# A change to a kernel

A Trainium2 kernel in raw Bass. Each change is traced through the code before it is run; then its result is given, and at the end why.

## The inputs

From the reference program:

~~~python
D_MODEL = 1024
BATCH = 1
SEQ = 1024
DEPTH = 2
N_HEADS_A = 8
HEAD_DIM = 64
WIDTH_A = N_HEADS_A * HEAD_DIM
N_IDX_HEADS = 8
IDX_DIM = 32
TOPK_MAX = 256
Q_BLOCK = 128
IDX_SCALE = (N_IDX_HEADS ** -0.5) * (IDX_DIM ** -0.5)
N_GROUPS_B = 8
GROUP_DIM_B = 64
WIDTH_B = N_GROUPS_B * GROUP_DIM_B
CHUNK = 128
IN_SPLITS = (WIDTH_A, HEAD_DIM, HEAD_DIM, N_IDX_HEADS * IDX_DIM, IDX_DIM, N_IDX_HEADS, WIDTH_B, WIDTH_B)
IN_WIDTH = WIDTH_A + 2 * HEAD_DIM + N_IDX_HEADS * IDX_DIM + IDX_DIM + N_IDX_HEADS + 2 * WIDTH_B
CONV_WIDTH = 31
D_FF = 4 * D_MODEL
ROPE_THETA = 10000.0
EPS = 1e-6
N_EVEN = (DEPTH + 1) // 2
N_ODD = DEPTH // 2
kernel_name = "hybrid_dsa_gmlp_conformer_block"
_drawn_inputs = setup_inputs
def setup_inputs(seed: int = 0) -> dict:
    key = jax.random.key(seed)
    ks = jax.random.split(key, 24)
    f32 = jnp.float32
    nrm = lambda k, shape, scale: jax.random.normal(k, shape, f32) * scale
    gain = lambda k, shape: 1.0 + 0.05 * jax.random.normal(k, shape, f32)
    x = jax.random.normal(ks[0], (BATCH, SEQ, D_MODEL), f32)
    offs = jax.random.randint(ks[1], (BATCH, 1), 0, 1024, dtype=jnp.int32)
    positions = (offs + jnp.arange(SEQ, dtype=jnp.int32)[None, :]).astype(jnp.int32)
    return {
        "x": x,
        "positions": positions,
        "ev_g_norm": gain(ks[2], (N_EVEN, D_MODEL)),
        "ev_w_in": nrm(ks[3], (N_EVEN, D_MODEL, IN_WIDTH), D_MODEL ** -0.5),
        "ev_g_q": gain(ks[4], (N_EVEN, HEAD_DIM)),
        "ev_g_k": gain(ks[5], (N_EVEN, HEAD_DIM)),
        "ev_g_kidx": gain(ks[6], (N_EVEN, IDX_DIM)),
        "ev_g_vb": gain(ks[7], (N_EVEN, WIDTH_B)),
        "ev_w_s": nrm(ks[8], (N_EVEN, N_GROUPS_B, CHUNK, CHUNK), 0.5 * CHUNK ** -0.5),
        "ev_b_s": 1.0 + nrm(ks[9], (N_EVEN, N_GROUPS_B, CHUNK), 0.05),
        "ev_w_out": nrm(ks[10], (N_EVEN, WIDTH_A + WIDTH_B, D_MODEL), (WIDTH_A + WIDTH_B) ** -0.5),
        "od_g_norm": gain(ks[11], (N_ODD, D_MODEL)),
        "od_w_pw1": nrm(ks[12], (N_ODD, D_MODEL, 2 * D_MODEL), D_MODEL ** -0.5),
        "od_w_dw": nrm(ks[13], (N_ODD, CONV_WIDTH, D_MODEL), CONV_WIDTH ** -0.5),
        "od_b_dw": nrm(ks[14], (N_ODD, D_MODEL), 0.01),
        "od_g_conv": gain(ks[15], (N_ODD, D_MODEL)),
        "od_w_pw2": nrm(ks[16], (N_ODD, D_MODEL, D_MODEL), D_MODEL ** -0.5),
        "ff_g_norm": gain(ks[17], (DEPTH, D_MODEL)),
        "ff_w1": nrm(ks[18], (DEPTH, D_MODEL, D_FF), D_MODEL ** -0.5),
        "ff_w2": nrm(ks[19], (DEPTH, D_FF, D_MODEL), 0.5 * D_FF ** -0.5),
    }
def setup_inputs(seed=0):
    import zlib
    import numpy as np
    out = dict(_drawn_inputs(seed))
    spreads = {}
    factors = {'ev_g_q': 8.0,
     'ev_g_k': 8.0,
     'ev_g_kidx': 5.064,
     'ev_g_vb': 7.143,
     'od_b_dw': 6.855,
     'ev_b_s': 4.107,
     'od_g_norm': 3.249,
     'od_g_conv': 3.043}
    for name, (base, spread) in spreads.items():
        noise = np.random.default_rng([zlib.crc32(name.encode()), seed]).standard_normal(out[name].shape)
        drawn = base * np.exp(spread * noise) if base else spread * noise
        out[name] = __import__('jax').numpy.asarray(drawn.astype(out[name].dtype))
    for name, factor in factors.items():
        out[name] = (out[name] * factor).astype(out[name].dtype)
    return out
~~~

## The kernel

This version passes the check below. Parts that the changes do not touch are left out, as marked.

~~~python
from contextlib import ExitStack
import numpy as np
import concourse.bass as bass
from concourse import mybir
ALU = mybir.AluOpType
ACT = mybir.ActivationFunctionType
F32 = mybir.dt.float32
F32R = mybir.dt.float32r
I32 = mybir.dt.int32
AX_X = mybir.AxisListType.X
P = 128
SEQ = 1024
D = 1024
KT = D // P
HALF = 512
HT = HALF // P
HEADS, HD = 8, 64
# ... lines 18 to 20 left out
GROUPS, GD = 8, 64
# ... lines 22 to 25 left out
KH = HD // 2 + ID // 2
C0 = 424
CHUNK_COLS = [C0, 512, 512, 512]
KV, QC, UC, VC = range(4)
NSTEP = 32
NEG = -1e30
TAKEN = -3e38
# ... lines 33 to 38 stand in the diff
          ("pw2", 0, PW2, 8), ("ff1", 0, FF1, 64), ("pw2", 1, PW2, 8), ("ff1", 1, FF1, 64)]
FIRST = {}
_n = 0
for _name, _half, _block, _count in STAGES:
    FIRST[_name, _half] = _n
# ... lines 44 to 53 stand in the diff
assert sum(TOPK_PLAN.values()) + len(TOPK_BESIDE) == LEFT_OUT
TOPK_ALONE = (30, 31)
# ... lines 56 to 69 stand in the diff
    found = [(k, 0, "k", t) for (at, k), t in KEYS_TURN.items() if at == s]
    found += [(k, 1, "qi", t) for (at, k), t in QI_TURN.items() if at == s]
    found += [(KT - 1 - (plan - 1 - n) * KT // plan, 2, "logit", first + n) for n in range(plan)]
    return sorted(found, key=lambda e: e[:2])
def planned_logits(s):
    return [n for _, _, kind, n in events(s) if kind == "logit"]
def transposition_groups():
    groups = []
    for s in range(NSTEP):
        for _, _, kind, t in events(s):
            if kind != "logit":
# ... lines 81 to 95 stand in the diff
CATS = [n for key, n in TR.items() if key[0] == "cat"]
LOGITS = [0, 0, 0]
for _t in range(2, 8):
    LOGITS.append(LOGITS[-1] + IH * ((_t + 4) // 4))
# ... lines 100 to 116 left out
def flat(buf, part, k):
    return buf[:, k, :] if part is None else buf[:, part, k, :]
def build(nc, x_t, positions, inv_freq, weights, gains, g_head, g_vb, w_s, b_s, w_dw, out_t):
    with ExitStack() as ctx:
        base = (nc.sbuf_base + 31) // 32 * 32
        def put(name, at, shape, dt=F32):
            size = int(np.prod(shape[1:])) * 4
            return nc.alloc_sbuf_tensor_at(name, shape, dt, offset=base + at), at + size
        KB = 1024
# ... lines 126 to 128 left out
        raw, _ = put("raw", 96 * KB, [P, 2, KT, P])
# ... lines 130 to 142 left out
        for half in range(2):
            odd_k, at_ki = put(f"odd_k_stack{half}", 126 * KB + half * 8 * KB, [P, 4, HD], F32R)
            odd_ki, _ = put(f"odd_ki_stack{half}", at_ki, [P, 3, ID], F32R)
            odd_stacks.append((odd_k, odd_ki))
        gh, a = put("gh", a, [P, HD + 2 * KH])
# ... lines 148 to 152 left out
        q_tok, _ = put("q_tok", 120 * KB, [P, 8, HEADS, HD])
        x_in, _ = put("x_in", 120 * KB, [P, KT, HALF])
        s_buf, a = put("s_buf", 0, [P, 2, SEQ])
        p_buf, a = put("p_buf", a, [P, 2, SEQ])
        pt_buf, a = put("pt_buf", a, [P, 2, SEQ])
        q_t0, a = put("q_t0", a, [P, HEADS, P], F32R)
        q_stack, a = put("q_stack", a, [P, HEADS, 2, HD], F32R)
        assert a <= 32 * KB
        k_t, a = put("k_t", 136 * KB, [P, SEQ], F32R)
        k_lo_t, a = put("k_lo_t", a, [P, SEQ], F32R)
        v_tok, a = put("v_tok", a, [P, 8, HD])
        score = [None, None]
        for t in range(2, 8):
            s, a = put(f"score{t}", a, [P, P * (t + 1)])
            score.append(s)
        early, _ = put("early", a, [P, 2, KT, P])
# ... lines 169 to 175 left out
        ones, a = put("ones", a, [P, P])
        tri, a = put("tri", a, [P, P])
        gain, a = put("gain", a, [P, 6, KT])
        wdw, a = put("wdw", a, [P, KT, CONV])
        small, a = put("small", a, [P, 176])
        at_sums = a
        sq_sum, a = put("sq_sum", a, [P, HALF])
        sq_ring, a = put("sq_ring", a, [P, 2, HALF])
        again = a
        qi_t0, a = put("qi_t0", again, [P, IH, P], F32R)
        qi_t1, _ = put("qi_t1", at_sums, [P, IH, P], F32R)
        qi_t = [qi_t0, qi_t1]
        qi_stack, a = put("qi_stack", a, [P, IH, 3, ID], F32R)
        ki_t, a = put("ki_t", a, [P, SEQ], F32R)
# ... lines 190 to 195 left out
        mask2, _ = put("mask2", a, [P, 3 * P])
# ... lines 197 to 208 left out
        def yflat(k, at):
            return y_buf[:, k, bass.ds(at, HALF)]
        def gflat(g, k):
            return gain[:, g, bass.ds(k, 1)]
        psum = nc.alloc_psum_tensor("psum", [P, 8, HALF], F32)
        pos_f = small[:, 0:8]
        r_tok = small[:, 8:16]
# ... lines 216 to 222 stand in the diff
        r_k = pool_var[:, 4:8].rearrange("p (a b) -> p a b", a=2)
        r_v = pool_var[:, 8:10]
        w_idx = [small[:, 80 + 8 * n:88 + 8 * n] for n in range(4)]
        r_q = small[:, 112:176].rearrange("p (t h) -> p t h", t=8)
        x_slot = [[x_in[:, k] for k in range(KT)],
# ... lines 228 to 233 left out
        early_in = [sem("early_in0"), sem("early_in1")]
# ... lines 235 to 242 left out
        landed = [sem("landed0"), sem("landed1")]
        hi_up = sem("hi_up")
        first_lo = sem("first_lo")
        second_lo = sem("second_lo")
        lo_up = sem("lo_up")
# ... lines 248 to 250 left out
        prep_sum = sem("prep_sum")
# ... lines 252 to 260 left out
        tr_up = sem("tr_up")
# ... lines 262 to 269 left out
        qk_masked = sem("qk_masked")
        tri_made = sem("tri_made")
        exp_up = sem("exp_up")
        pv_up = sem("pv_up")
# ... lines 274 to 306 left out
                   ("pw1", 1): (hid_buf, None), ("pw2", 0): (h_buf, hid_buf), ("ff1", 0): (hid_buf, h_buf),
                   ("pw2", 1): (hid_buf, h_buf), ("ff1", 1): (h_buf, hid_buf)}
        def name_of(stage, half):
# ... lines 310 to 319 stand in the diff
            def unit(w, block_index, slot):
                sp.wait_ge(lo_up, w - 1)
                sp.dma_start(raw[:, slot], weights[block_index]).then_inc(landed[slot], 16)
            def x_tile(half, k):
                if half and k == 0:
                    sp.wait_ge(prep_lo, KT)
                    sp.wait_ge(prep_sq, KT)
                sp.dma_start(x_slot[half][k], x_t[k, :, half * HALF:(half + 1) * HALF]).then_inc(x_in_full[k], 16)
            sp.dma_start(raw[:, 0], weights[0]).then_inc(landed[0], 16)
            sp.dma_start(raw[:, 1], weights[1]).then_inc(landed[1], 16)
            x_tile(0, 0)
            for w in range(2, 4):
                sp.dma_start(early[:, w - 2], weights[w]).then_inc(early_in[w - 2], 16)
            for k in range(1, KT):
                x_tile(0, k)
            sp.dma_start(inv_f[:], inv_freq).then_inc(rope_in, 16)
# ... lines 336 to 350 stand in the diff
                for r in range(2):
                    unit(16 + 2 * i + r, 2 * i + r, r)
            with sp.Fori(2, 8) as i:
                for r in range(2):
                    unit(16 + 2 * i + r, 2 * i + r, r)
            def stream(first, first_block, start, count):
                with sp.Fori(start // 2, count // 2) as i:
                    for r in range(2):
                        unit(32 + first + 2 * i + r, first_block + 2 * i + r, r)
            for name, half, first_block, count in STAGES:
                first = FIRST[name, half]
                if (name, half) == ("wout", 0):
                    stream(first, first_block, 0, 4)
                    sp.wait_ge(z_read, NSTEP)
                    sp.wait_ge(spat_used, 8)
                    sp.wait_ge(q_done, 8)
                    sp.wait_ge(logit_used, LOGITS[8])
                    sp.wait_ge(tr_read, TR["q", 0, 0])
                    sp.dma_start(xt0[:], x_t[:, :, 0:HALF].rearrange("k p n -> p k n")).then_inc(x_full, 16)
                    stream(first, first_block, 4, count)
                    continue
                if (name, half) == ("wout", 1):
                    stream(first, first_block, 0, 4)
                    sp.wait_ge(q_split, 8)
                    sp.dma_start(xt1[:], x_t[:, :, HALF:SEQ].rearrange("k p n -> p k n")).then_inc(x_full, 16)
# ... lines 376 to 378 left out
                if (name, half) == ("pw2", 1):
                    sp.wait_ge(unit_read, FIRST["ff1", 0] + 64)
                    sp.dma_start(out_t[:, :, 0:HALF].rearrange("k p n -> p k n"), xt0[:]).then_inc(out_sem, 16)
            for k in range(KT):
                sp.wait_ge(unit_read, NUNIT - KT + 1 + k)
                sp.dma_start(out_t[k, :, HALF:SEQ], xt1[:, k]).then_inc(out_sem, 16)
            sp.wait_ge(out_sem, 16 * (1 + KT))
        @block.tensor
        def _(pe):
# ... lines 388 to 391 left out
            def sums_by_token(sums, bank=7):
                for j in range(HT):
                    mm = nc.tensor.matmul(psum[:, bank, j:j + 1], sums[:, j * P:(j + 1) * P], ones[:, 0:1],
                                          start=True, stop=True)
                mm.then_inc(stat_up, 1)
            def broadcast_rms():
                mm = nc.tensor.matmul(psum[:, 7, :], ones[:], diag, start=True, stop=True)
                mm.then_inc(stat_bc, 1)
            def transpose_group(key, parts):
# ... lines 401 to 409 left out
                tr.then_inc(tr_up, 1)
            pe.wait_ge(consts_up, CONSTS)
            def project(s):
# ... lines 413 to 415 left out
                before = user_of_bank_before(s)
                if before is not None:
                    pe.wait_ge(z_read, before + 1)
                if bank_of(s) == 2 and half:
                    pe.wait_ge(x_var, 2)
                if j == 0:
                    if s == 0:
                        pe.wait_ge(first_lo, 3)
                        pe.wait_ge(second_lo, 1)
                    else:
                        pe.wait_ge(lo_up, 4 * (s // 4 + 1))
                acc = psum[:, bank_of(s), 0:n]
                for k in range(KT):
                    if c == KV and j == 0:
                        pe.wait_ge(prep_lo, half * KT + k + 1)
                    mm = products(acc, h_buf[:, 0, k, j * P:(j + 1) * P], h_buf[:, 1, k, j * P:(j + 1) * P],
                                  wb[:, 0, k, 0:n], wb[:, 1, k, 0:n], k == 0, k == KT - 1)
                    if k == KT - 1:
                        mm.then_inc(z_up, 1)
# ... lines 435 to 448 left out
            def index_logits(n):
                t, h, c0, c1 = LOGIT_TILES[n]
                if n == LOGITS[t]:
                    pe.wait_ge(tr_read, max(TR["qi", t, 1], TR["k", t, 0]) + 1)
# ... lines 453 to 458 left out
            def spatial(t):
# ... lines 460 to 464 left out
                for g in range(GROUPS):
                    mm = nc.tensor.matmul(psum[:, 7, g * GD:(g + 1) * GD], ws[:, g, :], qz[:, g * GD:(g + 1) * GD],
                                          start=True, stop=True)
                mm.then_inc(spat_up, 1)
            def sums_of_x(half):
                pe.wait_ge(prep_sum, KT * (half + 1))
# ... lines 471 to 473 left out
            def indexer_and_sums(s, k):
                if s == 3 and k == 0 or s == 15 and k == KT - 1:
                    sums_of_x(s // 15)
                for at, _, kind, n in events(s):
                    if at == k:
                        {"k": turn_keys, "qi": turn_index_queries, "logit": index_logits}[kind](n)
            for s in range(NSTEP):
# ... lines 481 to 483 left out
            def attention(half):
                if half:
                    pe.wait_ge(unit_read, FIRST["wout", 1])
                def cat(t):
                    for g, src in ((0, b_tok[:, t, :]), (1, a_tok[:])):
                        if g:
                            pe.wait_ge(att_norm, t + 1)
                        transpose_group(("cat", t, g), lambda bank: [
                            (bank[:, i * P:(i + 1) * P], src[:, i * P:(i + 1) * P]) for i in range(4)])
                def queries(t):
                    pe.wait_ge(q_split, t + 1)
                    for g in range(2):
                        transpose_group(("q", t, g), lambda bank: [
                            (bank[:, i * P:(i + 1) * P],
                             q_stack[:, 4 * g + i].bitcast(F32).rearrange("p a d -> p (a d)")) for i in range(4)])
                def scores(a):
# ... lines 500 to 512 stand in the diff
                        if a == 0:
                            pe.wait_ge(tri_made, 1)
                        mm = nc.tensor.matmul(dst[:, t * P:(t + 1) * P], ident[:], tri_up[:], start=False, stop=True)
                    mm.then_inc(qk_up, 1)
                def turn_probs(a):
                    t = a // 8
# ... lines 519 to 525 stand in the diff
                    pe.wait_ge(tr_read, TR["p", a, (t + 4) // 4 - 1] + 1)
                    if h == 0 and t % 4:
                        pe.wait_ge(att_norm, t)
# ... lines 529 to 552 stand in the diff
                if not isinstance(m, int) or m >= 4:
                    pe.wait_ge(unit_read, m - 3)
                for k in range(KT):
                    if ready is not None:
                        pe.wait_ge(ready, ready_at + k + 1)
                    cols = slice(slot * P, (slot + 1) * P)
                    mm = products(psum[:, slot, :], w_buf[:, 0, k, cols], w_buf[:, 1, k, cols],
                                  operand[:, 0, k, :], operand[:, 1, k, :], k == 0, k == KT - 1)
                mm.then_inc(unit_up, 1)
            def units(first, count, operand, ready=None, ready_at=0, after=()):
                for r in range(4):
                    unit(first + r, r, operand, ready if r == 0 else None, ready_at)
                    for at, job in after:
                        if at == r:
                            job()
                if count > 4:
                    with pe.Fori(1, count // 4) as i:
                        for r in range(4):
                            unit(first + 4 * i + r, r, operand)
            def rms_jobs(name, prep):
                def take():
                    pe.wait_ge(prep_sum, KT * (PREP[prep] + 1))
# ... lines 575 to 618 left out
        def _(pool):
# ... lines 620 to 634 left out
            pool.sem_inc(lo_up, 4)
# ... lines 636 to 643 left out
            def split_z(w):
                wb, cols, src = z_block(w)
                split_lo(w, src, wb[:, 0, :, cols], wb[:, 1, :, cols], first_lo if w < 4 else lo_up)
            T = nc.gpsimd.tensor_tensor
            def rope(x, t, heads, d):
                h = d // 2
                at = slice(0, h) if d == HD else slice(HD // 2, KH)
# ... lines 651 to 659 left out
            def index_queries(s, t):
                pool.wait_ge(z_read, s + 1)
                pool.wait_ge(rope_up, 1)
                if t > 2:
                    pool.wait_ge(tr_up, TR["qi", t - 1, 1] + 1)
# ... lines 665 to 669 left out
            def queries(s, t):
                pool.wait_ge(z_read, s + 1)
                pool.wait_ge(z_sq, t + 1)
                link(T(q_tok[:, t], q_tok[:, t], gh[:, None, 0:HD].broadcast_to([P, HEADS, HD]), ALU.mult))
                pool.wait_ge(z_proc, s + 1)
                link(nc.gpsimd.tensor_scalar(r_q[:, t, :], r_q[:, t, :], 1.0 / HD, EPS, ALU.mult, ALU.add))
                link(T(r_q[:, t, :], r_q[:, t, :], minus_half[:], ALU.pow))
                link(T(q_tok[:, t], q_tok[:, t], r_q[:, t, :][:, :, None].broadcast_to([P, HEADS, HD]), ALU.mult))
                rope(q_tok[:, t], t, HEADS, HD)
# ... lines 679 to 682 left out
            def rms_keys(s, t, n):
# ... lines 684 to 686 left out
                nc.gpsimd.tensor_scalar(pool_var[:, 0:1], st_k[:, t % 2, 0:1], 1.0 / HD, EPS, ALU.mult, ALU.add)
                link(nc.gpsimd.tensor_scalar(pool_var[:, 1:2], st_k[:, t % 2, 1:2], 1.0 / ID, EPS, ALU.mult, ALU.add))
                T(r_k[:, t % 2, :], pool_var[:, 0:2], minus_half[:, 0:2], ALU.pow).then_inc(r_up, 1)
            def rms_v(s, t, n):
                pool.wait_ge(z_read, s + 1)
                pool.wait_ge(r_up, n)
# ... lines 693 to 699 stand in the diff
                                    pattern=[[0, GROUPS], [1, P]], channel_multiplier=-1).then_inc(ws_up, 1)
            for s in range(NSTEP):
                c, t = s // 4 % 4, s // 16 * 4 + s % 4
# ... lines 703 to 708 stand in the diff
                if c == KV:
                    rms_keys(s, t, nth_rms)
                elif c == VC:
                    rms_v(s, t, nth_rms)
                for w in behind[1:]:
                    split_z(w)
                if s in QI_ROTATE:
                    t = QI_ROTATE[s]
# ... lines 717 to 720 left out
            def split_main(m, slot):
                cols = slice(slot * P, (slot + 1) * P)
                split_lo(32 + m, raw[:, slot % 2], w_buf[:, 0, :, cols], w_buf[:, 1, :, cols])
            for m in range(AHEAD):
                split_main(m, m)
            for t in range(len(Q_ROTATE), 8):
                queries(t // 4 * 16 + 4 + t % 4, t)
            def units(first, count, job=None, last=False):
                def group(i):
                    for r in range(4):
                        if not (last and isinstance(i, int) and i == count // 4 - 1 and r >= 4 - AHEAD):
                            split_main(first + 4 * i + r + AHEAD, (r + AHEAD) % 4)
                        if job:
                            job(i, r)
                with pool.Fori(0, count // 4 - last) as i:
# ... lines 736 to 760 left out
            for name, half, _, count in STAGES:
# ... lines 762 to 764 left out
                elif name == "pw1":
                    if half == 0:
                        pool.wait_ge(cat_lo, 16)
                        pool.wait_ge(pv_up, 64)
# ... lines 769 to 795 left out
        def _(act):
# ... lines 797 to 803 left out
            def prep(k, src, dst, g):
                nc.scalar.activation(flat(dst, 0, k), src, ACT.Copy, scale=gflat(g, k)).then_inc(prep_hi, 1)
            def square(n0, k, ring, src):
                n = n0 + k
                if not isinstance(n, int) or n >= 2:
                    wait_apart(act, prep_sum, n - 1, passed_s)
                nc.scalar.activation(sq_ring[:, ring], src, ACT.Square).then_inc(prep_sq, 1)
            def split_z(w):
# ... lines 812 to 821 stand in the diff
            link(nc.scalar.activation(junk[:, 0:KT], gain[:, 0, :], ACT.Square))
            for w in range(4):
                split_z(w)
# ... lines 825 to 832 stand in the diff
                half, c, j = s // 16, s // 4 % 4, s % 4
                t = 4 * half + j
                src, r = psum[:, bank_of(s), 0:CHUNK_COLS[c]], r_tok[:, t:t + 1]
# ... lines 836 to 838 left out
                if c == KV:
# ... lines 840 to 846 left out
                    for n, (at, d) in enumerate(((0, HD // 2), (HD // 2, ID // 2))):
                        nc.scalar.activation(junk[:, n * HD:n * HD + 2 * d].rearrange("p (a d) -> p a d", a=2),
                                             keys[:, :, at:at + d], ACT.Square, scale=r,
                                             accum_out=st_k[:, t % 2, n:n + 1])
                    nc.scalar.activation(v_tok[:, t, :], src[:, V0:V0 + HD], ACT.Copy, scale=r)
                    nc.scalar.activation(zt[:, t % 3], src, ACT.Copy, scale=r).then_inc(z_read, 1)
                elif c == QC:
# ... lines 854 to 856 left out
                    nc.scalar.activation(qz[:], src, ACT.Square, scale=r).then_inc(z_sq, 1)
                    nc.scalar.activation(q_tok[:, t].rearrange("p h d -> p (h d)"), src, ACT.Copy, scale=r
                                         ).then_inc(z_read, 1)
                elif c == UC:
                    nc.scalar.activation(b_tok[:, t, :], src, ACT.Gelu_apprx_tanh, scale=r).then_inc(z_read, 1)
                else:
# ... lines 863 to 865 left out
                    link(nc.scalar.activation(qz[:], src, ACT.Gelu_apprx_tanh, scale=r))
                    nc.scalar.activation(src, qz[:], ACT.Square, accum_out=vsum[:, t % 2:t % 2 + 1]
                                         ).then_inc(z_read, 1)
            def keys_out(t):
                act.wait_ge(tr_up, TR["k", t, 0] + 1)
                bank, cols = psum[:, 4 + TR["k", t, 0] % 3, :], slice(t * P, (t + 1) * P)
                nc.scalar.copy(k_t[:, cols], bank[:, 0:P])
                nc.scalar.copy(k_lo_t[:, cols], bank[:, P:2 * P])
                nc.scalar.copy(ki_t[0:3 * ID, cols], bank[0:3 * ID, 2 * P:3 * P]).then_inc(tr_read, 1)
            def index_queries_out(t):
                for g in range(2):
                    n = TR["qi", t, g]
                    act.wait_ge(tr_up, n + 1)
                    if t > 3:
                        act.wait_ge(logit_up, LOGITS[t - 1])
                    nc.scalar.copy(qi_t[t % 2][0:3 * ID, 4 * g:4 * g + 4, :].rearrange("p h n -> p (h n)"),
                                   psum[0:3 * ID, 4 + n % 3, :]).then_inc(tr_read, 1)
            def relu(n):
                t, h, c0, c1 = LOGIT_TILES[n]
# ... lines 885 to 889 left out
                nc.scalar.activation(tmp[:, n % 2, 0:c1 - c0], psum[:, 2 + n % 2, 0:c1 - c0], ACT.Relu
                                     ).then_inc(logit_relu, 1)
            for s in range(NSTEP):
                for w in units_behind(s):
                    split_z(w)
                if s == 15:
                    act.wait_ge(z_up, 16)
                    for k in range(KT):
                        act.wait_ge(x_in_full[k], 32)
                        prep(k, x_slot[1][k], h_buf, G_EV)
# ... lines 900 to 902 left out
                if s in X_SQUARES:
                    for k in X_SQUARES[s]:
                        act.wait_ge(x_in_full[k], 32)
                        square(KT, k, k % 2, x_slot[1][k])
            def split_main(m, slot, landings):
                if not isinstance(m, int) or m >= 4:
                    act.wait_ge(unit_up, m - 3)
                if isinstance(m, int) and m < 4:
                    act.wait_ge(z_up, NSTEP)
                act.wait_ge(landed[slot % 2], 16 * landings)
                nc.scalar.activation(w_buf[:, 0, :, slot * P:(slot + 1) * P], raw[:, slot % 2], ACT.Copy
                                     ).then_inc(hi_up, 1)
            def attention(half):
                def bank_out(key, dst, rows=slice(0, P), cols=HALF):
                    n = TR[key]
                    act.wait_ge(tr_up, n + 1)
                    return nc.scalar.copy(dst, psum[rows, 4 + n % 3, 0:cols])
                def cat(t):
                    j = t % 4
                    for g in range(2):
                        n = TR["cat", t, g]
                        act.wait_ge(tr_up, n + 1)
                        nc.scalar.copy(hid_buf[:, 0, branch_rows(g), j * P:(j + 1) * P],
                                       psum[:, 4 + n % 3, :].rearrange("p (k n) -> p k n", k=4)).then_inc(cat_hi, 1)
                        act.wait_ge(cat_hi, 2 * t + g + 1)
                        act.sem_inc(tr_read, 1)
                if half == 0:
                    act.wait_ge(z_up, NSTEP)
                def queries(t):
                    for g in range(2):
                        bank_out(("q", t, g), q_t[t % 2][:, 4 * g:4 * g + 4, :].rearrange("p h n -> p (h n)")
# ... lines 934 to 946 stand in the diff
                        n = P * (t + 1)
# ... lines 948 to 967 stand in the diff
                def group(i):
# ... lines 969 to 975 stand in the diff
                    for i in range(count // 4):
                        group(i)
                    return
                with act.Fori(0, count // 4 - last) as i:
# ... lines 980 to 982 left out
            def final(first, half, name, g, dst):
                n0 = KT * PREP[name]
                def job(i, r):
                    k = 4 * i + r
                    wait_apart(act, unit_read, first + 4 * i + r + 1, passed_s)
                    prep(k, flat(xt[half], None, k), dst, g)
                    square(n0, k, r % 2, flat(xt[half], None, k))
                return job
            def again(half, name, g, dst):
                n0 = KT * PREP[name]
                def job(i, r):
                    k = 4 * i + r
                    prep(k, flat(xt[half], None, k), dst, g)
                    square(n0, k, r % 2, flat(xt[half], None, k))
                return job
            def swish(half, dst):
                def job(i, r):
# ... lines 1000 to 1005 left out
                    nc.scalar.activation(flat(dst, 0, k), v_ring[:, r % 2], ACT.Copy).then_inc(act_hi, 1)
# ... lines 1007 to 1080 left out
        def _(dve):
# ... lines 1082 to 1117 left out
            def add_squares(n, ring):
                dve.wait_ge(prep_sq, n + 1)
                if not isinstance(n, int) or n >= 1:
                    dve.wait_ge(prep_sum, n)
                V.tensor_tensor(sq_sum[:], sq_sum[:], sq_ring[:, ring], ALU.add).then_inc(prep_sum, 1)
# ... lines 1123 to 1125 left out
            def rms_x(half):
# ... lines 1127 to 1129 left out
                V.tensor_scalar(st_v, psum[:, 2 if half else 7, 0:HT], 1.0 / D, EPS, ALU.mult, ALU.add).then_inc(x_var, 1)
            dve.sem_inc(conv_sum, CREDIT)
            clear_sum()
            wb, cols, src = z_block(1)
            dve.wait_ge(hi_up, 2)
            V.tensor_tensor(wb[:, 1, :, cols], src, wb[:, 0, :, cols].bitcast(F32), ALU.subtract).then_inc(second_lo, 1)
# ... lines 1136 to 1167 left out
            def process_keys(s, t, n):
# ... lines 1169 to 1184 left out
                if t >= 2:
                    dve.wait_ge(tr_up, TR["k", t - 2, 0] + 1)
# ... lines 1187 to 1209 left out
            def gate_v(t):
                dve.wait_ge(spat_up, t + 1)
                groups = psum[:, 7, :].rearrange("p (g d) -> p g d", g=GROUPS)
                link(V.tensor_tensor(groups, groups, bs[:][:, :, None].broadcast_to([P, GROUPS, GD]), ALU.add))
                V.tensor_tensor(b_tok[:, t, :], b_tok[:, t, :], psum[:, 7, :], ALU.mult).then_inc(spat_used, 1)
            def index_scores(n):
                t, h, c0, c1 = LOGIT_TILES[n]
                dve.wait_ge(logit_relu, n + 1)
                scores = score[t][:, ::-1] if t == 2 else score[t][:]
                dst, src, w = scores[:, c0:c1], tmp[:, n % 2, 0:c1 - c0], w_idx[t % 4][:, h:h + 1]
# ... lines 1220 to 1229 left out
            def topk_maxima(z, tiles, done):
                if not isinstance(done, int) or done:
                    wait_apart(dve, topk_step, done - (len(tiles) - 1) + z, passed_v)
                V.max(top8[z], score[tiles[z]][:]).then_inc(topk_step, 1)
# ... lines 1234 to 1248 left out
            def split_queries(t):
                dve.wait_ge(q_done, t + 1)
                if t % 4:
                    dve.wait_ge(tr_up, TR["q", t - 1, 1] + 1)
# ... lines 1253 to 1258 left out
            for s in range(NSTEP):
# ... lines 1260 to 1280 left out
                else:
                    if t % 4:
                        gate_v(t - 1)
                    if s == 31:
                        dve.wait_ge(z_up, NSTEP)
# ... lines 1286 to 1296 left out
            def attention(half):
                def cat(t):
                    j = t % 4
                    for g in range(2):
                        n = TR["cat", t, g]
                        dve.wait_ge(cat_hi, 2 * t + g + 1)
                        cols = slice(j * P, (j + 1) * P)
                        V.tensor_tensor(hid_buf[:, 1, branch_rows(g), cols],
                                        psum[:, 4 + n % 3, :].rearrange("p (k n) -> p k n", k=4),
                                        hid_buf[:, 0, branch_rows(g), cols].bitcast(F32), ALU.subtract
                                        ).then_inc(cat_lo, 1)
                def normalise(t):
                    dve.wait_ge(exp_up, 8 * t + 8)
                    link(V.reciprocal(r_inv, row_sum[t % 2]))
                    dve.wait_ge(pv_up, 8 * t + 8)
                    V.tensor_tensor(a_tok[:].rearrange("p (n d) -> p n d", n=HEADS),
                                    psum[:, 7, :].rearrange("p (n d) -> p n d", n=HEADS),
                                    r_inv[:, :, None].broadcast_to([P, HEADS, HD]), ALU.mult).then_inc(att_norm, 1)
                def mask(t):
                    if t >= 2:
                        dve.wait_ge(topk_step, {2: 4 * LEFT_OUT, 3: STEPS_01, 4: STEPS_01 + 4 * ROUNDS
                                                }.get(t, STEPS_01 + 8 * ROUNDS))
                        if t == 2:
                            link(V.tensor_scalar(mask2[:], score[t][:, ::-1], 0.1 * NEG, -NEG, ALU.is_lt, ALU.mult))
                        else:
                            link(V.tensor_scalar(score[t][:], score[t][:], 0.9 * TAKEN, -NEG, ALU.is_gt, ALU.mult))
                first, end = 32 * half, 32 * half + 32
                if half == 0:
                    V.tensor_scalar(tri_up[:], tri[:], -1.0, None, ALU.mult).then_inc(tri_made, 1)
                mask(4 * half)
                for a in range(first, end):
# ... lines 1328 to 1348 stand in the diff
                    if a == 0:
                        gate_v(7)
                    for n in range(sum(TOPK_HEADS[:a]), sum(TOPK_HEADS[:a + 1])):
# ... lines 1352 to 1358 left out
            def units(first, count, *jobs):
# ... lines 1360 to 1364 left out
                with dve.Fori(0, count // 4) as i:
                    group(i)
            def add_residual(first, half):
                def job(i, r):
# ... lines 1369 to 1373 left out
                    V.tensor_tensor(x, x, psum[:, r, :], ALU.add).then_inc(unit_read, 1)
                return job
            def final(half, name, g, dst):
                n0 = KT * PREP[name]
                def job(i, r):
                    prep(n0, 4 * i + r, r % 2, flat(xt[half], None, 4 * i + r), dst, g)
                return job
            def convolve(half, first_step, end_step):
                for n in range(first_step, end_step):
                    k, ct = CONV_ORDER[n]
                    acc = psum[:, CONV_BANK + ct % 3, :]
# ... lines 1385 to 1500 left out
def kernel(**inputs):
# ... lines 1502 to 1505 left out
    def units_of(w):
        rows, cols = w.shape
# ... lines 1508 to 1518 left out
    weights = np.concatenate(z_blocks + [units_of(np.asarray(inputs["ev_w_out"])[0])[0], mlp_blocks(0),
# ... lines 1520 to 1548 left out
~~~

## The check

Each version is built for the chip and then run in the instruction-level simulator with its race detector on. The run must end, and the outputs must be finite and agree with the reference within bounds. A version can fail by a data race, a semaphore race, a deadlock, NaN or inf, wrong values, a read of memory that it has not written, or a refusal by the build. The simulator fills memory that was never written with NaN and refuses most reads of bytes that still belong to an earlier tile.

## Change 1, to the kernel above

~~~diff
--- before.py
+++ after.py
@@ -33,6 +33,7 @@
 G_EV, G_FF0, G_OD, G_CONV, G_FF1, B_DW = range(6)
 ZB = 16
 WOUT, FF0, PW1, PW2, FF1 = ZB, ZB + 8, ZB + 72, ZB + 88, ZB + 96
+EARLY = (2, 3, 6, 7)
 NBLOCK = ZB + 160
 STAGES = [("wout", 0, WOUT, 8), ("ff0", 0, FF0, 64), ("wout", 1, WOUT, 8), ("pw1", 0, PW1, 16),
           ("ff0", 1, FF0, 64), ("pw1", 1, PW1, 16),
@@ -44,10 +45,12 @@
     _n += _count
 NUNIT = _n
 AHEAD = 3
-CAT_AT, Q_AT = 4, 6
+NORM_AT, CAT_AT, Q_AT = (3, 2), (5, 4), 6
+IN_FLIGHT = (4, 2)
+TURN_LAG = (3, 2)
 KEYS_TURN = {(5, 3): 0, (6, 1): 1, (6, 7): 2, (7, 6): 3, (19, 1): 4, (20, 1): 5, (21, 1): 6, (22, 1): 7}
 QI_TURN = {(5, 5): 2, (7, 0): 3, (20, 4): 4, (22, 2): 5, (24, 0): 6, (26, 0): 7}
-LOGIT_PLAN = {7: 8, 8: 8, 21: 4, 22: 6, 23: 6, 24: 8, 25: 8, 26: 8, 27: 8, 28: 4, 29: 4, 30: 4, 31: 4}
+LOGIT_PLAN = {7: 8, 8: 6, 9: 2, 21: 4, 22: 6, 23: 6, 24: 8, 25: 8, 26: 8, 27: 8, 28: 4, 29: 4, 30: 4, 31: 4}
 TOPK_PLAN = {9: 2, 10: 2, 11: 2}
 TOPK_BESIDE = (12, 13, 14, 15, 20, 21, 22, 23, 28, 29)
 LEFT_OUT = P // 8
@@ -56,14 +59,14 @@
 TOPK_BEHIND = [4 * LEFT_OUT + 2 * n for n in range(len(TOPK_ALONE), ROUNDS - LEFT_OUT)]
 TOPK_HEADS = [n < len(TOPK_BEHIND) for n in range(64)]
 STEPS_01 = 2 * (LEFT_OUT + ROUNDS)
-X_SQUARES = {8: (0, 1, 2), 9: (3, 4, 5), 10: (6, 7)}
+X_SQUARES = {4: (0, 1), 5: (2, 3, 4), 6: (5, 6, 7)}
 SPATIAL_AT = {13: 0, 14: 1, 15: 2, 18: 3, 29: 4, 30: 5, 31: 6}
-QI_ROTATE = {3: 2, 6: 3, 18: 4, 20: 5, 22: 6, 25: 7}
+QI_ROTATE = {3: 2, 5: 3, 18: 4, 20: 5, 22: 6, 25: 7}
 Q_ROTATE = {7: 0, 11: 1, 23: 2, 27: 3}
 LOGIT_TILES = [(t, h, c0, min(c0 + HALF, P * (t + 1))) for t in range(2, 8) for h in range(IH)
                for c0 in range(0, P * (t + 1), HALF)]
 def units_behind(s):
-    return {0: (s + 4, s + 5), 1: (s + 5,), 2: (s + 5,), 3: ()}[s % 4] if s < NSTEP - 4 else ()
+    return {0: (s + 4, s + 5), 1: (s + 5,), 2: (s + 5,), 3: ()}[s % 4] if 4 <= s < NSTEP - 4 else ()
 def events(s):
     plan = LOGIT_PLAN.get(s, 0)
     first = sum(n for at, n in LOGIT_PLAN.items() if at < s)
@@ -81,15 +84,16 @@
                 groups += [(kind, t, g) for g in range(1 + (kind == "qi"))]
     for half in range(2):
         groups += [("q", 4 * half, 0), ("q", 4 * half, 1)]
-        for a in range(32 * half, 32 * half + 34):
+        lag = TURN_LAG[half]
+        for a in range(32 * half, 32 * half + 32 + lag):
             t, h = a // 8, a % 8
             if a < 32 * half + 32:
-                if h == CAT_AT and t % 4:
+                if h == CAT_AT[half] and t % 4:
                     groups += [("cat", t - 1, 0), ("cat", t - 1, 1)]
                 if h == Q_AT and t % 4 < 3:
                     groups += [("q", t + 1, 0), ("q", t + 1, 1)]
-            if a >= 32 * half + 2:
-                groups += [("p", a - 2, g) for g in range(((a - 2) // 8 + 4) // 4)]
+            if a >= 32 * half + lag:
+                groups += [("p", a - lag, g) for g in range(((a - lag) // 8 + 4) // 4)]
         groups += [("cat", 4 * half + 3, 0), ("cat", 4 * half + 3, 1)]
     return {key: n for n, key in enumerate(groups)}
 TR = transposition_groups()
@@ -216,7 +220,7 @@
         st_v, st_y, st_a = small[:, 16:20], small[:, 20:24], small[:, 24:28]
         top8 = [small[:, 28:36], small[:, 36:44]]
         row_sum = [small[:, 44:52], small[:, 52:60]]
-        neg_max = small[:, 60:62]
+        neg_max = small[:, 60:64]
         r_inv = small[:, 64:72]
         vsum = small[:, 72:74]
         st_k = small[:, 74:78].rearrange("p (a b) -> p a b", a=2)
@@ -310,10 +314,21 @@
             return f"{stage}_{half}"
         def stacks_of(t):
             return odd_stacks[t // 4] if t % 2 else (k_stack, ki_stack)
+        def slot(buf, a, n):
+            if a < 32:
+                return buf[:].rearrange("p a (b n) -> p (a b) n", b=2)[:, a % 4, 0:n]
+            return buf[:, a % 2, 0:n]
+        def logits_of(a, n):
+            if a < 32:
+                return psum[:, a % 4, 0:n]
+            return psum[:, 2 * (a % 2):2 * (a % 2) + 2, :].rearrange("p b n -> p (b n)")[:, 0:n]
+        def bias_of(a):
+            at = a % IN_FLIGHT[a // 32]
+            return neg_max[:, at:at + 1]
         def z_block(w):
             at = w % 4 * P
             n = min(P, CHUNK_COLS[w // 4 % 4] - at)
-            src = early[:, w - 2, :, 0:n] if w in (2, 3) else raw[:, w % 2, :, 0:n]
+            src = (early if w in EARLY else raw)[:, w % 2, :, 0:n]
             return (hid_buf, w_buf)[w // 4 % 2], slice(at, at + n), src
         @block.sync
         def _(sp):
@@ -336,15 +351,17 @@
             sp.dma_start(pos_i[:], positions).then_inc(rope_in, 16)
             for dst, src in ((gh[:], g_head), (gvb[:], g_vb), (bs[:], b_s), (ws[:], w_s)):
                 sp.dma_start(dst, src).then_inc(consts_in, 16)
-            for w in range(4, 6):
-                sp.wait_ge((first_lo, second_lo)[w - 4], 1)
-                sp.dma_start(raw[:, w % 2], weights[w]).then_inc(landed[w % 2], 16)
+            for w, buf, arrived, lo, at in ((4, raw, landed, first_lo, 1), (5, raw, landed, second_lo, 1),
+                                            (6, early, early_in, first_lo, 2), (7, early, early_in, first_lo, 3)):
+                sp.wait_ge(lo, at)
+                sp.dma_start(buf[:, w % 2], weights[w]).then_inc(arrived[w % 2], 16)
             sp.dma_start(wdw[:], w_dw).then_inc(consts_in, 16)
-            for w in range(6, 8):
-                unit(w, w, w % 2)
             for k in range(KT):
                 x_tile(1, k)
-            with sp.Fori(4, 8) as i:
+            for w in range(8, 10):
+                sp.wait_ge(lo_up, w - 3)
+                sp.dma_start(raw[:, w % 2], weights[w]).then_inc(landed[w % 2], 16)
+            with sp.Fori(5, 8) as i:
                 for r in range(2):
                     unit(2 * i + r, 2 * i + r, r)
             with sp.Fori(0, 2) as i:
@@ -500,13 +517,14 @@
                     t, h = a // 8, a % 8
                     if h == 0:
                         pe.wait_ge(tr_read, TR["q", t, 1] + 1)
-                    if a >= 2:
-                        pe.wait_ge(qk_masked, a - 1)
-                    if 2 <= a < 18:
-                        pe.wait_ge(exp_up, a - 1)
+                    before = a - IN_FLIGHT[half]
+                    if before >= 0:
+                        pe.wait_ge(qk_masked, before + 1)
+                        if before < 16:
+                            pe.wait_ge(exp_up, before + 1)
                     for c0 in range(0, P * (t + 1), HALF):
                         c1 = max(min(c0 + HALF, P * (t + 1)), c0 + 2 * P)
-                        dst = psum[:, 2 * (a % 2) + c0 // HALF, 0:c1 - c0]
+                        dst = psum[:, (2 * (a % 2) if half else a % 4) + c0 // HALF, 0:c1 - c0]
                         nc.tensor.matmul(dst, q_t[t % 2][:, h, :], k_t[:, c0:c1], start=True, stop=False)
                         mm = nc.tensor.matmul(dst, q_t[t % 2][:, h, :], k_lo_t[:, c0:c1], start=False, stop=t >= 2)
                     if t < 2:
@@ -519,7 +537,7 @@
                     pe.wait_ge(exp_up, a + 1)
                     for g in range((t + 4) // 4):
                         transpose_group(("p", a, g), lambda bank: [
-                            (bank[:, (b % 4) * P:(b % 4 + 1) * P], p_buf[:, a % 2, b * P:(b + 1) * P])
+                            (bank[:, (b % 4) * P:(b % 4 + 1) * P], slot(p_buf, a, SEQ if half else HALF)[:, b * P:(b + 1) * P])
                             for b in range(4 * g, min(4 * g + 4, t + 1))])
                 def values(a):
                     t, h = a // 8, a % 8
@@ -529,24 +547,25 @@
                     if a == 0:
                         pe.wait_ge(spat_used, 8)
                     for b in range(t + 1):
-                        mm = nc.tensor.matmul(psum[:, 7, h * HD:(h + 1) * HD], pt_buf[:, a % 2, b * P:(b + 1) * P],
+                        mm = nc.tensor.matmul(psum[:, 7, h * HD:(h + 1) * HD], slot(pt_buf, a, SEQ if half else HALF)[:, b * P:(b + 1) * P],
                                               v_tok[:, b, :], start=(b == 0), stop=(b == t))
                     mm.then_inc(pv_up, 1)
                 first, end = 32 * half, 32 * half + 32
                 queries(4 * half)
                 if half == 0:
                     spatial(7)
-                for a in range(first, end + 3):
+                lag = TURN_LAG[half]
+                for a in range(first, end + lag + 1):
                     if a < end:
-                        if a % 8 == CAT_AT and a // 8 % 4:
+                        if a % 8 == CAT_AT[half] and a // 8 % 4:
                             cat(a // 8 - 1)
                         if a % 8 == Q_AT and a // 8 % 4 < 3:
                             queries(a // 8 + 1)
                         scores(a)
-                    if first + 2 <= a < end + 2:
-                        turn_probs(a - 2)
-                    if a >= first + 3:
-                        values(a - 3)
+                    if first + lag <= a < end + lag:
+                        turn_probs(a - lag)
+                    if a >= first + lag + 1:
+                        values(a - lag - 1)
                 cat(4 * half + 3)
             def unit(m, slot, operand, ready=None, ready_at=0):
                 pe.wait_ge(lo_up, 32 + m + 1)
@@ -693,7 +712,7 @@
                 link(nc.gpsimd.tensor_scalar(pool_var[:, 2:3], vsum[:, t % 2:t % 2 + 1], 1.0 / HALF, EPS,
                                              ALU.mult, ALU.add))
                 T(r_v[:, t % 2:t % 2 + 1], pool_var[:, 2:3], minus_half[:, 0:1], ALU.pow).then_inc(r_up, 1)
-            for w in (0, 2, 3):
+            for w in (0, 2, 3, 4, 5, 6):
                 split_z(w)
             pool.wait_ge(consts_in, CONSTS_IN)
             nc.gpsimd.affine_select(out=ws[:], in_=ws[:], compare_op=ALU.is_ge, fill=0.0, base=0,
@@ -703,6 +722,8 @@
                 nth_rms = s // 16 * 8 + s % 16 // 12 * 4 + s % 4
                 if s in (0, 15):
                     rms_x(s // 15)
+                if s == 0:
+                    split_z(7)
                 behind = units_behind(s)
                 for w in behind[:1]:
                     split_z(w)
@@ -812,10 +833,10 @@
                 wb, cols, src = z_block(w)
                 if w >= 8 and w % 4 == 0:
                     act.wait_ge(z_up, w - 4)
-                if w in (2, 3):
-                    act.wait_ge(early_in[w - 2], 16)
+                if w in EARLY:
+                    act.wait_ge(early_in[w % 2], 16 * (w // 4 + 1))
                 else:
-                    act.wait_ge(landed[w % 2], 16 * (w // 2 + (w < 2)))
+                    act.wait_ge(landed[w % 2], 16 * (w // 2 + 1 - (w >= 4) - (w >= 8)))
                 nc.scalar.activation(wb[:, 0, :, cols], src, ACT.Copy).then_inc(hi_up, 1)
             act.dma_start(gain[:], gains).then_inc(gains_in, 16)
             act.wait_ge(gains_in, 16)
@@ -825,8 +846,10 @@
             for k in range(KT):
                 act.wait_ge(x_in_full[k], 16)
                 prep(k, x_slot[0][k], h_buf, G_EV)
-            for k in range(KT):
-                square(0, k, k % 2, x_slot[0][k])
+            for w in range(4, 8):
+                split_z(w)
+                for k in (2 * w - 8, 2 * w - 7):
+                    square(0, k, k % 2, x_slot[0][k])
             act.wait_ge(rope_arg, 1)
             nc.scalar.activation(rope_tables[:], rope_tables[:], ACT.Sin).then_inc(rope_up, 1)
             def evacuate(s):
@@ -934,13 +957,14 @@
                                  ).then_inc(tr_read, 1)
                 first, end = 32 * half, 32 * half + 32
                 queries(4 * half)
-                for a in range(first, end + 2):
+                lag, slots = TURN_LAG[half], IN_FLIGHT[half]
+                for a in range(first, end + lag):
                     t, h = a // 8, a % 8
                     if a in (2, 4, 6):
                         m = a // 2 - 1
-                        split_main(m, m, 16 + m // 2)
+                        split_main(m, m, 15 + m // 2)
                     if a < end:
-                        if h == CAT_AT and t % 4:
+                        if h == CAT_AT[half] and t % 4:
                             cat(t - 1)
                         if h == Q_AT and t % 4 < 3:
                             queries(t + 1)
@@ -948,20 +972,19 @@
                         if h == 0 and t % 4 >= 2:
                             act.wait_ge(att_norm, t - 1)
                         act.wait_ge(qk_masked, a + 1)
-                        if a >= first + 2:
-                            act.wait_ge(tr_up, TR["p", a - 2, ((a - 2) // 8 + 4) // 4 - 1] + 1)
-                        logits = s_buf[:, a % 2, 0:n] if t >= 2 else psum[:, 2 * (a % 2), 0:n]
-                        nc.scalar.activation(p_buf[:, a % 2, 0:n], logits, ACT.Exp,
-                                             bias=neg_max[:, a % 2:a % 2 + 1], scale=-1.0,
+                        if a >= first + slots:
+                            act.wait_ge(tr_up, TR["p", a - slots, ((a - slots) // 8 + 4) // 4 - 1] + 1)
+                        logits = slot(s_buf, a, n) if t >= 2 else logits_of(a, n)
+                        nc.scalar.activation(slot(p_buf, a, n), logits, ACT.Exp, bias=bias_of(a), scale=-1.0,
                                              accum_out=row_sum[t % 2][:, h:h + 1]).then_inc(exp_up, 1)
-                    if a >= first + 2:
-                        b = a - 2
+                    if a >= first + lag:
+                        b = a - lag
                         n = P * (b // 8 + 1)
-                        if b >= 2:
-                            act.wait_ge(pv_up, b - 1)
+                        if b >= slots:
+                            act.wait_ge(pv_up, b - slots + 1)
                         for g in range((b // 8 + 4) // 4):
                             cols = min(HALF, n - g * HALF)
-                            bank_out(("p", b, g), pt_buf[:, b % 2, g * HALF:g * HALF + cols], cols=cols
+                            bank_out(("p", b, g), slot(pt_buf, b, n)[:, g * HALF:g * HALF + cols], cols=cols
                                      ).then_inc(tr_read, 1)
                 cat(4 * half + 3)
             def units(first, count, job=None, last=False):
@@ -969,7 +992,7 @@
                     for r in range(4):
                         if not (last and isinstance(i, int) and i == count // 4 - 1 and r >= 4 - AHEAD):
                             split_main(first + 4 * i + r + AHEAD, (r + AHEAD) % 4,
-                                       16 + first // 2 + 2 * i + (r + AHEAD) // 2)
+                                       15 + first // 2 + 2 * i + (r + AHEAD) // 2)
                         if job:
                             job(i, r)
                 if first == 0:
@@ -1328,21 +1351,21 @@
                     t, h = a // 8, a % 8
                     n = P * (t + 1)
                     dve.wait_ge(qk_up, a + 1)
-                    logits = psum[:, 2 * (a % 2):2 * (a % 2) + 2, :].rearrange("p b n -> p (b n)")
-                    s, m = s_buf[:, a % 2], neg_max[:, a % 2:a % 2 + 1]
-                    if a >= 2:
-                        dve.wait_ge(exp_up, a - 1)
+                    if a >= IN_FLIGHT[half]:
+                        dve.wait_ge(exp_up, a - IN_FLIGHT[half] + 1)
+                    logits, m = logits_of(a, n), bias_of(a)
                     if t >= 2:
-                        V.tensor_tensor_reduce(out=s[:, 0:n], in0=logits[:, 0:n], in1=(mask2 if t == 2 else score[t])[:], scale=1.0,
+                        V.tensor_tensor_reduce(out=slot(s_buf, a, n), in0=logits,
+                                               in1=(mask2 if t == 2 else score[t])[:], scale=1.0,
                                                scalar=-NEG, op0=ALU.add, op1=ALU.min, accum_out=m
                                                ).then_inc(qk_masked, 1)
                     else:
-                        V.tensor_reduce(m, logits[:, 0:n], AX_X, ALU.min).then_inc(qk_masked, 1)
-                    if h == 2 and t % 4:
+                        V.tensor_reduce(m, logits, AX_X, ALU.min).then_inc(qk_masked, 1)
+                    if h == NORM_AT[half] and t % 4:
                         if t % 4 >= 2:
                             dve.wait_ge(cat_hi, 2 * (t - 1))
                         normalise(t - 1)
-                    if h == CAT_AT and t % 4:
+                    if h == CAT_AT[half] and t % 4:
                         cat(t - 1)
                     if h == Q_AT - 3 and t % 4 < 3:
                         split_queries(t + 1)
~~~

### Trace

**Step 1. The hunks, in order.**
- Tables: `EARLY`, `NORM_AT`, `CAT_AT`, `IN_FLIGHT=(4,2)`, `TURN_LAG=(3,2)`. `LOGIT_PLAN` is 7:8, 8:6, 9:2. `X_SQUARES` moves from steps 8-10 to 4-6, and `QI_ROTATE` moves t=3 from step 6 to 5. `units_behind` starts at s=4.
- `TR` order follows the per-half lag.
- `neg_max` widens to columns 60:64 of `small`.
- New `slot`, `logits_of`, `bias_of`; `z_block` uses `early` for w=2,3,6,7.
- SP: loads of w=4..9 are reordered on `landed`, `early_in`, `first_lo`, `second_lo`, `lo_up`.
- PE attention: banks 0-3 by `a % 4` in half 0, with new lags.
- Pool: splits w=4..6 early and w=7 at s=0.
- ACT: landing counts, w=4..7 splits interleaved with the squares, attention slots.
- DVE: same slots, with `NORM_AT` and `CAT_AT` per half.

**Step 2. Do the landing counts agree with the loads?**
Slot 0 of `raw` now receives w=0,4,8,10,...,30. The factor `w // 2 + 1 - (w >= 4) - (w >= 8)` gives 1 at w=0, 2 at w=4, 3 at w=8, 4 at w=10 and 14 at w=30. That is 2 + 12 = 14 loads. The main stream starts at `15 + m // 2`, which is 15 for m=0. `early_in` expects 16 for w=2 and 32 for w=6. All of these match.

**Step 3. Is a weight slot overwritten too soon?**
w=6 waits `first_lo >= 2`. Pool splits 0, 2, 3 in order, so w=2 is split by then; w=7 waits 3. w=8 waits `lo_up >= 5`: the credit of 4 plus w=4, the last user of `raw` slot 0. w=9 waits 6, covering w=5. `sp.Fori(5, 8)` resumes at w=10 with `lo_up >= 9`, covering w=8. Closed by `sp.wait_ge(lo_up, w - 3)`. The inside of `split_lo` is left out.

**Step 4. Does the startup block itself?**
ACT's split of w=4 needs `first_lo` 1, w=5 needs `second_lo` 1, and w=6, 7 need `first_lo` 2 and 3. None of these needs a square. `x_tile(1, 0)` waits `prep_sq >= 8`; the eight squares sit between splits whose loads are all issued earlier on SP. No cycle shows. PE at s=4 needs `lo_up >= 8`, and Pool reaches 8 with `split_z(7)` after `rms_x`.

**Step 5. Attention in half 0.**
For a<32, t is at most 3, so n is at most 512: one bank and one 512-column slot. `slot` views [P, 2, 1024] as four slots of 2 KiB. PE at a=4 reuses bank 0 after `qk_masked >= 1` and `exp_up >= 1`. For a=16..31 the exponential reads `s_buf`, so PE needs only `qk_masked`; at a=20, before=16 skips only the exponential wait.

ACT reuses `p_buf` at a=4 after the group of `("p", 0, 0)`, and `pt_buf` at b=4 after `pv_up >= 1`. At the switch, a=32 writes 4 KiB slots: ACT has drained b=29..31 through a=34 of the first half, and `bank_out` waits `tr_up` for them. The later `pt_buf` write at b=32 waits `pv_up >= 31` (b - 2 + 1); slot 0 there covers old quarter slots 0 and 1, last used by a=28 and 29. For b=33 the wait is 32, covering 30 and 31.

On DVE, a=32 overwrites `s_buf` slots last read by a=28 and 29 and waits `exp_up >= 31`. PE at a=32 writes banks 0 and 1: the units between are covered by `pe.wait_ge(unit_read, FIRST["wout", 1])`, and attention's own last readers there, a=28 and 29, by `qk_masked >= 31`. These close.

**Step 6. Normalisation order.**
In half 0, `values(a - 4)` for the previous t's h=7 is issued in iteration h=3. DVE normalises at h=3 after masking that score, and PE has issued `scores` at h=3 before those values. PE's `cat` sits at h=5. In iteration h=4, `values` for h=0 waits `att_norm >= t`, which DVE supplies after the h=3 values. No cycle appears.

**Step 7. The moved squares: who else owns those bytes?**
The addresses are consecutive lines:
- `sq_sum, a = put("sq_sum", a, [P, HALF])` at `at_sums`, 2 KiB per partition.
- `sq_ring` follows, two slots of 2 KiB.
- `qi_t1, _ = put("qi_t1", at_sums, [P, IH, P], F32R)`: 8 x 128 x 4 = 4 KiB from `at_sums`.

So `qi_t1` covers `sq_sum` and `sq_ring[:, 0]`. `qi_t[t % 2]` is `qi_t1` for t=3, and `QI_TURN` has `(7, 0): 3`.

In the old order t=3 is written at step 7, and its logits (8 to 15) end at step 8. The second half's squares begin at step 8, stay until `sums_of_x(1)` at s=15, and t=5 returns at step 22. The two tenants were separated in time.

Now squares n=8..15 come at steps 4, 5, 6. At step 7 `index_queries_out(3)` writes `qi_t[t % 2][0:3 * ID, 4 * g:4 * g + 4, :]`, partitions 0:96. Group g=0 covers exactly `sq_sum`, and g=1 covers `sq_ring[:, 0]`. The sum is still wanted: PE reads it at `s == 15 and k == KT - 1`.

**Step 8. Is the ACT write ordered after DVE's last additions?**
ACT's last square, n=15 at step 6, waits `prep_sum >= 14`, which completes additions n=0..13 only. Additions n=14 and 15 write `sq_sum`, and n=14 reads `sq_ring[:, 0]`. ACT then proceeds to the `qi_t1` copy, whose printed waits are `tr_up >= n + 1` and, only for t>3, `logit_up`. For t=3 no wait names `prep_sum`.

`tr_up` comes from PE's turn of Pool-rotated queries, now rotated at s=5; no printed line makes that depend on additions 14 and 15. The waits at lines 435-448, 836-838 and 854-856 are left out; a `z_proc` wait there could order DVE's earlier work, but its place relative to the additions is unseen.

**Step 9. What if a hidden wait did order them?**
PE would then sum transposed index queries instead of squares on partitions 0:96, so `r_tok` of the second half would be wrong. The place of the second `clear_sum` is left out; clearing after step 7 would lose the sum or strike `qi_t1` while logits of t=3, now ending at step 9, still read it. No placement lets both tenants live.

**Step 10. Weighing.**
The weight streaming and the four-slot attention hold. The `qi_t1` write for t=3 into live `sq_sum` is a certain conflict on every schedule. By the printed waits it is also unordered with DVE additions 14 and 15, so the race detector should report it before values are compared. Wrong values is the second possibility.

Verdict before the run: it fails with a data race (chance of passing: 5 in 100).

### Result

The version read memory that it had not written, or went out of bounds.

~~~text
RuntimeError: Attempt to read data for sbuf tensor sq_sum_101 (id: 58) accessed memory that's potentially conflicting with
  - qi_t1_104 (line 128, 
~~~

## Trying a fix

Step 7 found this: the moved `X_SQUARES` keeps `sq_sum` live from step 4 to 15, while `QI_TURN[(7, 0)]` has `qi_t1` written over it, as the message, cut after `line 128`, names. The squares must start once logits 8 to 15, now ending at step 9, have read `qi_t1`.

~~~diff
--- before.py
+++ after.py
@@ -60,5 +60,5 @@
 TOPK_HEADS = [n < len(TOPK_BEHIND) for n in range(64)]
 STEPS_01 = 2 * (LEFT_OUT + ROUNDS)
-X_SQUARES = {4: (0, 1), 5: (2, 3, 4), 6: (5, 6, 7)}
+X_SQUARES = {9: (0, 1, 2), 10: (3, 4, 5), 11: (6, 7)}
 SPATIAL_AT = {13: 0, 14: 1, 15: 2, 18: 3, 29: 4, 30: 5, 31: 6}
 QI_ROTATE = {3: 2, 5: 3, 18: 4, 20: 5, 22: 6, 25: 7}
~~~

Squares at steps 9 to 11 put the sum behind the last two logits of t=3 and well before `sums_of_x(1)` at step 15; t=5 takes `qi_t1` only at step 22. The kernel before had the same relation one step earlier. The risk is the left-out second `clear_sum`: it likely follows the first step of `X_SQUARES`, but its place is not shown. Chance of passing: 66 in 100.

The patched version passed the check.

The run confirms that squares at steps 9 to 11 remove the refused read; it was not repeated on a chip. This cures the shared tenancy in time, but gives up the earlier squares. "The squares must start once logits 8 to 15" have read is too strong: giving `qi_t1` bytes that neither `sq_sum` nor `sq_ring` shares would also remove the overlap, if SBUF has the room. The forecast's placement of the second `clear_sum` was a guess at left-out lines; the pass does not show that placement. The order within step 9, logits 14 and 15 before the first square writes `sq_ring[:, 0]`, also rests on left-out lines.

## Why change 1 failed

Bytes that two tensors share may pass to the second only after the last use of what the first holds there, that is, unless the first is written again before its next read; the check's description gives the simulator's refusal, and the code gives the overlap. Before the change, squares at steps 8 to 10 followed the t=3 tenancy, and t=5 returned only at step 22. A chip would also be harmed (not run): partitions 0 to 95 of the sum would hold index queries.

The trace in hindsight. Step 7 reached the cause; the ranking in step 10 failed: "By the printed waits it is also unordered with DVE additions 14 and 15, so the race detector should report it before values are compared." That turned an order missing from the printed waits, which left-out waits might supply, into the first failure. The certain conflict was the later read of `sq_sum`.

Step 9 took that read to yield wrong sums, which holds for a chip, and step 10 named only wrong values as second. The check states that the simulator "refuses most reads of bytes that still belong to an earlier tile", and a read of `sq_sum` after `qi_t1`, put over the same bytes, has been written is that case. PE's own `pe.wait_ge(tr_read, max(TR["qi", t, 1], TR["k", t, 0]) + 1)`, met before step 15, showed the order.

The race suspected in step 8 was neither shown nor ruled out by the failing run: the cut message does not name the reading instruction, and a late addition also reads `sq_sum`.

To carry over. When a schedule change moves a buffer's lifetime, list every other name put over its bytes and compare first write to last read or write for each. If an overlaid buffer is written before a certain later read of the old one over the same bytes, and the old one is not written again between, expect this simulator's refusal of that read, since it refuses most such reads. A race that left-out waits might rule out is the less certain forecast.
